# A change to a kernel

A Trainium2 kernel in Tile for eight cores. Each change is traced through the code before it is run; then its result is given, and at the end why.

## The inputs

From the reference program:

~~~python
D_MODEL = 2048
BATCH = 1
SEQ = 256
DEPTH = 1
CHUNK = 64
D_MIX = D_MODEL
GMLP_HEADS = 8
GMLP_HEAD_DIM = 128
GMLP_WIDTH = GMLP_HEADS * GMLP_HEAD_DIM
GMLP_BLOCK = 128
MLA_HEADS = 8
MLA_NOPE = 128
MLA_ROPE = 64
MLA_QK = MLA_NOPE + MLA_ROPE
MLA_V = 128
MLA_WIDTH = MLA_HEADS * MLA_V
MLA_Q_RANK = 512
MLA_KV_RANK = 256
ROPE_THETA = 10000.0
Q_BLOCK = 128
PEER_HEADS = 8
PEER_N_KEYS = 128
PEER_N_EXPERTS = PEER_N_KEYS * PEER_N_KEYS
PEER_D_KEY = 256
PEER_D_HALF = PEER_D_KEY // 2
PEER_TOPK = 16
PEER_TOKEN_BLOCK = 128
RMS_EPS = 1e-6
IN_COLS = 2 * GMLP_WIDTH + MLA_Q_RANK + MLA_KV_RANK + MLA_ROPE
SPLIT_POINTS = (2 * GMLP_WIDTH, 2 * GMLP_WIDTH + MLA_Q_RANK, 2 * GMLP_WIDTH + MLA_Q_RANK + MLA_KV_RANK)
kernel_name = "hybrid_gmlp_mla_peer_block"
_drawn_inputs = setup_float32
def setup_float32(seed: int = 0) -> dict:
    key = jax.random.key(0)
    ks = jax.random.split(key, 18)
    f32 = jnp.float32
    nrm = lambda k, shape, scale: jax.random.normal(k, shape, f32) * scale
    gain = lambda k, n: 1.0 + 0.05 * jax.random.normal(k, (DEPTH, n), f32)
    return {
        "x": nrm(ks[0], (BATCH, SEQ, D_MODEL), 1.0),
        "norm_mix_g": gain(ks[1], D_MODEL),
        "w_in": nrm(ks[2], (DEPTH, D_MODEL, IN_COLS), D_MODEL ** -0.5),
        "gmlp_vnorm_g": gain(ks[3], GMLP_WIDTH),
        "gmlp_ws": nrm(ks[4], (DEPTH, GMLP_HEADS, GMLP_BLOCK, GMLP_BLOCK), GMLP_BLOCK ** -0.5),
        "gmlp_bs": 1.0 + nrm(ks[5], (DEPTH, GMLP_HEADS, GMLP_BLOCK), 0.1),
        "mla_qnorm_g": gain(ks[6], MLA_Q_RANK),
        "mla_w_uq": nrm(ks[7], (DEPTH, MLA_Q_RANK, MLA_HEADS * MLA_QK), MLA_Q_RANK ** -0.5),
        "mla_kvnorm_g": gain(ks[8], MLA_KV_RANK),
        "mla_w_ukv": nrm(ks[9], (DEPTH, MLA_KV_RANK, MLA_HEADS * (MLA_NOPE + MLA_V)), MLA_KV_RANK ** -0.5),
        "mla_qk_q_g": gain(ks[10], MLA_QK),
        "mla_qk_k_g": gain(ks[11], MLA_QK),
        "w_out": nrm(ks[12], (DEPTH, D_MIX, D_MODEL), D_MIX ** -0.5),
        "norm_ffn_g": gain(ks[13], D_MODEL),
        "peer_w_q": nrm(ks[14], (DEPTH, D_MODEL, PEER_HEADS * PEER_D_KEY), D_MODEL ** -0.5),
        "peer_subkeys": nrm(ks[15], (DEPTH, PEER_HEADS, 2, PEER_N_KEYS, PEER_D_HALF), PEER_D_HALF ** -0.5),
        "peer_u": nrm(ks[16], (DEPTH, PEER_N_EXPERTS, D_MODEL), D_MODEL ** -0.5),
        "peer_v": nrm(ks[17], (DEPTH, PEER_N_EXPERTS, D_MODEL), PEER_HEADS ** -0.5),
    }
def setup_float32(seed=0):
    import zlib
    import numpy as np
    out = dict(_drawn_inputs(seed))
    spreads = {}
    factors = {'mla_qnorm_g': 4.453,
     'mla_kvnorm_g': 4.081,
     'mla_qk_q_g': 4.693,
     'mla_qk_k_g': 4.761,
     'gmlp_vnorm_g': 8.0,
     'gmlp_bs': 3.117,
     'norm_ffn_g': 3.927}
    for name, (base, spread) in spreads.items():
        noise = np.random.default_rng([zlib.crc32(name.encode()), seed]).standard_normal(out[name].shape)
        drawn = base * np.exp(spread * noise) if base else spread * noise
        out[name] = __import__('jax').numpy.asarray(drawn.astype(out[name].dtype))
    for name, factor in factors.items():
        out[name] = (out[name] * factor).astype(out[name].dtype)
    return out
def setup_inputs():
    return {k: jnp.asarray(v).astype(jnp.bfloat16) for k, v in setup_float32(0).items()}
~~~

## The kernel

This version passes the check below. Parts that the changes do not touch are left out, as marked.

~~~python
import numpy as np
import ml_dtypes
import concourse.bass as bass
from concourse import mybir
AL = mybir.AluOpType
AF = mybir.ActivationFunctionType
AX = mybir.AxisListType
BF = mybir.dt.bfloat16
F32 = mybir.dt.float32
U32 = mybir.dt.uint32
C8 = ("core_a", "core_b", "hbm")
EPS = 1e-6
# ... lines 13 to 33 left out
    for tt in range(2):
# ... lines 35 to 44 left out
def kernel(tc, ins, outs):
    nc = tc.nc
    out = outs[0]
    mm = nc.tensor.matmul
    tr = nc.tensor.transpose
    V, S, G, Q = nc.vector, nc.scalar, nc.gpsimd, nc.sync
    ET = mybir.EngineType
    import contextlib
    with contextlib.ExitStack() as es:
        P = es.enter_context(tc.sbuf_pool(name="sb", bufs=1))
        PT = es.enter_context(tc.psum_pool(name="pt", bufs=2))
        PP = es.enter_context(tc.psum_pool(name="pp", bufs=4))
        es.enter_context(nc.allow_non_contiguous_dma("small gains"))
        VR = es.enter_context(tc.sbuf_pool(name="vr", bufs=1))
        UR = es.enter_context(tc.sbuf_pool(name="ur", bufs=1))
        top = [36 * 1024, 28 * 1024, 20 * 1024, 0]
        def sb(shape, dt, name, **k):
            return P.tile(shape, dt, name=name, **k)
        def va(shape, dt, name, off=None):
            n = int(np.prod(shape[1:])) * (4 if dt in (F32, U32) else 2)
            n = (n + 31) // 32 * 32
            if off is None:
                z = int(name in ("pr", "prb", "x2T", "sq", "PTs", "qkT")) or 2 * int(name in ("qkR", "krr", "t1", "t2", "qkb")) or 3 * int(name in ("ctb", "stb", "u1", "uT", "krs", "t3", "t4", "bsB", "vm", "gB"))
                off = top[z]
                top[z] += n
                assert top[0] <= 56 * 1024 and top[1] <= 36 * 1024 and top[2] <= 28 * 1024 and top[3] <= 8192, (name, top)
            return VR.tile(shape, dt, name=name, offset=off)
        def ur(shape, dt, name, slot):
            return UR.tile(shape, dt, name=name, offset=slot * 4096)
        def pt():
            return PT.tile([128, 1024], BF, name="ptt", tag="ptt")
        def pp():
            return PP.tile([128, 512], F32, name="ppt", tag="ppt")
        def pu():
            return PT.tile([128, 512], F32, name="put", tag="put")
        def after(inst, prev):
            tc.add_manual_dep(
                inst.ins, prev.ins.name,
                mybir.DependencyInfo(mybir.DependencyClass.Sync, mybir.DependencyReason.DATA), reason="load order",
            )
        identF = sb([128, 128], F32, "identF")
        G.memset(identF[:], 0.0)
        G.affine_select(
            out=identF[:], in_=identF[:], pattern=[[-1, 128]], compare_op=AL.not_equal, fill=1.0, base=0, channel_multiplier=1
# ... lines 89 to 94 stand in the diff
        G.memset(mhalf[:], -0.5)
        onesF = sb([128, 128], F32, "onesF")
        G.memset(onesF[:], 1.0)
        ones = sb([128, 128], BF, "ones")
        G.memset(ones[:], 1.0)
        zrow = va([1, 128], BF, "zrow")
        krow = va([1, 2, 256], BF, "krow")
        io16 = sb([128, 16, 16], BF, "io16")
        ioC = sb([128, 128, 16], BF, "ioC")
        def rpow(dst, src, n):
            G.tensor_tensor(out=dst, in0=src, in1=mhalf[0 : src.shape[0], 0:n], op=AL.pow)
        T = [sb([128, 8, 256], BF, f"T{i}") for i in range(4)]
        stC = sb([8, 256], F32, "stC")
        stV = sb([8, 256], F32, "stV")
        x2A = [sb([128, 8, 256], BF, f"x2A{m}") for m in range(2)]
        st2A = sb([8, 256], F32, "st2A")
        R4 = [sb([128, 48], BF, f"R4_{i}") for i in range(2)]
        cAll, mixA, mixB = T[0], T[1], T[2]
        Gr = [T[0], T[1]]
        RS = [T[2], T[3]]
        shared = [*T, stC, stV, *x2A, st2A, *R4]
        cc = es.enter_context(
            tc.collective(replica_groups=[list(range(8))], shared_outs=[t[:] for t in shared], sems=16)
        )
        sems = list(cc.sems)
        es.enter_context(tc.manual_schedule(engines={ET.PE, ET.Activation, ET.DVE, ET.SP}))
        def bcast(dst, src, **pat):
            s = sems.pop(0)
            inc = cc.remote_dma_broadcast_einops(dst, src, remote_sem=s, **pat)
            cc.wait_inc(s, inc, acquire=[dst])
        x_sb = va([128, 2, 2048], BF, "x_sb", 0)
        xin = ins["x"]
        for tt in range(2):
            Q.dma_start(out=x_sb[:, tt, :], in_=xin[0, tt * 128 : tt * 128 + 128, :])
        gmix = va([128, 16], BF, "gmix")
        S.dma_start(out=gmix[:], in_=ins["norm_mix_g"][0, :].rearrange("(p k) -> p k", k=16))
        S.dma_start(out=grow[0:4, :], in_=ins["mla_qnorm_g"][0, :].rearrange("(k p) -> k p", p=128))
        S.dma_start(out=grow[4:6, :], in_=ins["mla_kvnorm_g"][0, :].rearrange("(k p) -> k p", p=128))
        S.dma_start(out=grow[6:8, 0:64], in_=ins["mla_kvnorm_g"][0, 192:256].partition_broadcast(2))
        pid = Q.partition_id()
        win = va([128, 16, 384], BF, "win", 8192)
        w_in = ins["w_in"]
        def wcols(off):
            return w_in[0, :, bass.ds(off, 128)].rearrange("(p k) c -> p k c", k=16)
        c6 = (pid + 2) >> 3
        c7 = (pid + 1) >> 3
        wc = wcols(nc.s_assert_within(2048 + pid * 128 - c6 * 64 - c7 * 128, 2048, 2752))
# ... lines 142 to 147 stand in the diff
        cst = va([128, 260], F32, "cst")
        ctab = nc.inline_tensor(_consts(), name="ctab")
        Q.dma_start(out=cst[:], in_=ctab[:])
        brow = va([1, 2, 128], BF, "brow")
        Q.dma_start(out=brow[:, 0, :], in_=ins["gmlp_vnorm_g"][0:1, :])
        Q.dma_start(out=brow[:, 1, :], in_=ins["gmlp_bs"][0, 0:1, :])
# ... lines 154 to 159 stand in the diff
        Q.dma_start(out=wuq[:], in_=ins["mla_w_uq"][0, :, :].rearrange("(k p) c -> p k c", p=128))
        wukv = va([128, 2, 256], BF, "wukv")
        Q.dma_start(out=wukv[:], in_=ins["mla_w_ukv"][0, :, :].rearrange("(k p) c -> p k c", p=128))
        gate1 = []
        gate1.append(Q.dma_start(out=win[:, :, 0:128], in_=wcols(pid * 128)))
        gffn = sb([128, 2], BF, "gffn")
        gate1.append(Q.dma_start(out=gffn[:], in_=ins["norm_ffn_g"][0, :].rearrange("(p m) -> p m", m=2)))
        sk = va([128, 2, 128], BF, "sk")
        gate1.append(Q.dma_start(out=sk[:], in_=ins["peer_subkeys"][0, 0, :, :, :].rearrange("h n d -> n h d")))
        wout = va([128, 16, 256], BF, "wout", 57344)
        woutr = ins["w_out"][0, :, :].rearrange("(k p) c -> p k c", p=128)
        gate1.append(Q.dma_start(out=wout[:, 0:8, :], in_=woutr[:, 0:8, :]))
        xc = va([128, 2, 256], BF, "xc")
        gate1.append(Q.dma_start(out=xc[:], in_=xin[0, :, bass.ds(pid * 256, 256)].rearrange("(a p) c -> p a c", p=128)))
        gate1.append(Q.dma_start(out=wout[:, 8:16, :], in_=woutr[:, 8:16, :]))
        G.memset(zrow[:], 0.0)
        G.memset(zrow[:, 0:64], 1.0)
        G.memset(krow[:], 0.0)
        G.memset(krow[:, 0, 64:256], -1e30)
        G.memset(krow[:, 1, 192:256], -1e30)
        G.iota(io16[:], [[0, 16], [1, 16]], base=0, channel_multiplier=0, allow_small_or_imprecise_dtypes=True)
        G.iota(ioC[:], [[1, 128], [0, 16]], base=0, channel_multiplier=0, allow_small_or_imprecise_dtypes=True)
        UT = [None] * 16
        ust = [None] * 16
        Vt = [None] * 16
        wq = sb([128, 8, 2, 256], BF, "wq")
        def load_u(i):
            ust[i] = P.tile([128, 2048], BF, name="ust", tag="ust", bufs=2)
            return Q.dma_start(out=ust[i][:], in_=ins["peer_u"][0, i * 128 : i * 128 + 128, :])
        def trans_u(i, engines):
            UT[i] = ur([128, 16, 128], BF, f"UT{i}", i)
            for h in range(2):
                p = pt()
                for kk in range(8):
                    k = h * 8 + kk
                    R, m = k // 2, k % 2
                    tr(p[:, kk * 128 : kk * 128 + 128], ust[i][:, R * 256 + m : R * 256 + 256 : 2], ident[:])
                dst, src = UT[i][:, h * 8 : h * 8 + 8, :], p[:].rearrange("p (a b) -> p a b", a=8)
                if engines[h] == "v":
                    V.tensor_copy(dst, src)
                else:
                    S.copy(dst, src)
        def load_wq():
            return Q.dma_start(out=wq[:], in_=ins["peer_w_q"][0, :, :].rearrange("(r p m) c -> p r m c", p=128, m=2))
        def load_v(i):
            Vt[i] = VR.tile([128, 2048], BF, name=f"V{i}", offset=i * 4096)
# ... lines 206 to 214 stand in the diff
            S.activation(junk[:], x_sb[:, tt, :], AF.Square, scale=2048 ** -0.5, accum_out=ssx[:, tt : tt + 1])
        gmixf = va([128, 16], F32, "gmixf")
        V.tensor_copy(gmixf[:], gmix[:])
        gm1 = va([128, 16], F32, "gm1")
        V.tensor_scalar(out=gm1[:], in0=gmix[:], scalar1=-1.0, scalar2=None, op0=AL.add)
        xT = va([128, 16, 256], BF, "xT", 20480)
        for tt in range(2):
            for h in range(2):
                p = pt()
# ... lines 224 to 235 stand in the diff
        pc = pp()
        for k in range(16):
            mm(pc[:, 0:256], lhsT=win[:, k, 256:384], rhs=xT[:, k, :], start=k == 0, stop=False)
        rxp = pp()
        mm(rxp[:, 256:257], lhsT=grow[:], rhs=oh8[:], start=True, stop=True)
        for k in range(16):
            mm(pc[:, 0:256], lhsT=wd[:, k, :], rhs=xT[:, k, :], start=False, stop=k == 15)
        mm(rxp[:, 0:256], lhsT=onesF[:], rhs=dgx[:], start=True, stop=True)
        rxB = va([128, 256], F32, "rxB")
        gcol = va([128, 8], F32, "gcol")
        V.tensor_copy(rxB[:], rxp[:, 0:256])
        V.tensor_copy(gcol[:, 0:1], rxp[:, 256:257])
        c1 = va([128, 256], F32, "c1")
        V.tensor_tensor(out=c1[:], in0=pc[:, 0:256], in1=rxB[:], op=AL.mult)
        cT = va([128, 256], BF, "cT")
        g1 = V.tensor_scalar(out=cT[:], in0=c1[:], scalar1=gcol[:, 0:1], scalar2=None, op0=AL.mult)
# ... lines 252 to 401 stand in the diff
            msv = va([128, 2], F32, "msv")
# ... lines 403 to 408 stand in the diff
                mm(pr3[:, tt * 128 : tt * 128 + 128], lhsT=vs[:, tt, :], rhs=wsT[:], start=True, stop=True)
            av = va([128, 2, 128], F32, "av")
            V.scalar_tensor_tensor(
# ... lines 412 to 417 stand in the diff
        PTs = va([128, 3, 128], BF, "PTs")
        smx = va([128, 2], F32, "smx")
        ssm = va([128, 2], F32, "ssm")
        pr = va([128, 2, 256], F32, "pr")
        prb = va([128, 2, 256], BF, "prb")
        pS = [pp(), pp()]
        for tt in range(2):
            n = 128 * (tt + 1)
            q0 = tt * 128
            mm(pS[tt][:, 0:n], lhsT=zrow[:], rhs=krow[:, tt, 0:n], start=True, stop=False)
            mm(pS[tt][:, 0:n], lhsT=qkR[:, 0, q0 : q0 + 128], rhs=qkR[:, 1, 0:n], start=False, stop=False)
            mm(pS[tt][:, 0:n], lhsT=qkT[:, 0, q0 : q0 + 128], rhs=qkT[:, 1, 0:n], start=False, stop=True)
# ... lines 430 to 438 stand in the diff
            n = 128 * (tt + 1)
# ... lines 440 to 445 stand in the diff
            V.tensor_copy(PTs[:, tt : tt + tt + 1, :], pPT[:, tt * 128 : tt * 128 + n].rearrange("p (a b) -> p a b", b=128))
            for b in range(tt + 1):
                mm(pb2[:, q0 : q0 + 128], lhsT=vm[:, b, :], rhs=PTs[:, tt + b, :], start=b == 0, stop=b == tt)
# ... lines 449 to 457 stand in the diff
            for R in range(8):
# ... lines 459 to 470 stand in the diff
        S.activation(sq[:], x2T[:], AF.Square)
        pst = pp()
        for m in range(2):
            mm(pst[0:1, 0:256], lhsT=ones[:, 0:1], rhs=sq[:, m, :], start=m == 0, stop=m == 1)
        s2f = sb([1, 256], F32, "s2f")
        V.tensor_copy(s2f[:], pst[0:1, 0:256])
        bcast(st2A[:], s2f[:], repeat="R p t -> S (R p) t")
        p = pt()
        for h in range(2):
            tr(p[:, h * 128 : h * 128 + 128], sk[:, h, :], ident[:])
        skT = sb([128, 2, 128], BF, "skT")
        V.tensor_copy(skT[:], p[:, 0:256].rearrange("p (a b) -> p a b", a=2))
        trans_u(2, "vs")
        trans_u(3, "vs")
        x2r = sb([128, 2, 256], F32, "x2r")
        for tt in range(2):
            pr2 = pp()
            for m in range(2):
                tr(pr2[:, m * 128 : m * 128 + 128], x2T[:, m, tt * 128 : tt * 128 + 128], identF[:])
            V.tensor_copy(x2r[:, tt, :].rearrange("p (a b) -> p b a", b=2), pr2[:, 0:256].rearrange("p (b a) -> p b a", b=2))
        r2 = sb([128, 2], F32, "r2")
        r2s = sb([128, 2], F32, "r2s")
        dg = sb([128, 256], F32, "dg")
        rB = sb([128, 256], F32, "rB")
        def norm2():
            r2p = pp()
            for tt in range(2):
                mm(r2p[:, 256 + tt : 257 + tt], lhsT=st2A[:, tt * 128 : tt * 128 + 128], rhs=s2k[:], start=True, stop=True)
            V.tensor_scalar(out=r2s[:], in0=r2p[:, 256:258], scalar1=EPS, scalar2=None, op0=AL.add)
            rpow(r2[:], r2s[:], 2)
            for tt in range(2):
                V.tensor_scalar(out=dg[:, tt * 128 : tt * 128 + 128], in0=identF[:], scalar1=r2[:, tt : tt + 1], scalar2=None, op0=AL.mult)
            mm(r2p[:, 0:256], lhsT=onesF[:], rhs=dg[:], start=True, stop=True)
            V.tensor_copy(rB[:], r2p[:, 0:256])
        s2k = sb([8, 1], F32, "s2k")
        V.tensor_copy(s2k[:], cst[0:8, 259:260])
        A = sb([128, 16, 256], BF, "A")
        pas = {}
        def u_mm(i2):
            pa = pas[i2] = pu()
            for j in range(2):
                i = i2 * 2 + j
                for m in range(2):
                    for R in range(8):
                        mm(pa[:, j * 256 : j * 256 + 256], lhsT=UT[i][:, R * 2 + m, :], rhs=x2A[m][:, R, :], start=m + R == 0, stop=m + R == 8)
        def u_act(i2):
            at = P.tile([128, 2, 256], F32, name="at", tag="at", bufs=2)
            V.tensor_tensor(out=at[:], in0=pas[i2][:].rearrange("p (a b) -> p a b", a=2), in1=rB[:].unsqueeze(1).to_broadcast([128, 2, 256]), op=AL.mult)
            S.activation(A[:, i2 * 2 : i2 * 2 + 2, :], at[:], AF.Gelu_apprx_tanh)
# ... lines 520 to 537 left out
        def queries():
            pq2 = [pp(), pp()]
            for m in range(2):
                for h in range(2):
                    for R in range(8):
                        mm(pq2[h][:, 0:256], lhsT=wq[:, R, m, h * 128 : h * 128 + 128], rhs=x2A[m][:, R, :], start=m + R == 0, stop=m + R == 8)
            S.copy(qs[:, 0, :], pq2[0][:, 0:256])
            V.tensor_copy(qs[:, 1, :], pq2[1][:, 0:256])
        def scores(tt):
            pss[tt] = pp()
            for h in range(2):
                mm(pss[tt][:, h * 128 : h * 128 + 128], lhsT=qs[:, h, tt * 128 : tt * 128 + 128], rhs=skT[:, h, :], start=True, stop=True)
# ... lines 550 to 557 left out
        def topk_b(tt):
            V.tensor_copy(mif[:, tt, :, :], mi[:, tt, :, :])
            V.tensor_tensor(
                out=cand[:], in0=mv[:, tt, 0, :].unsqueeze(2).to_broadcast([128, 16, 16]),
                in1=mv[:, tt, 1, :].unsqueeze(1).to_broadcast([128, 16, 16]), op=AL.add,
# ... lines 563 to 570 left out
            V.tensor_scalar(out=nb[:, tt : tt + 1], in0=tv[:, tt, 0:1], scalar1=r2[:, tt : tt + 1], scalar2=-1.0, op0=AL.mult, op1=AL.mult)
            S.activation(ge[:, tt, :], tv[:, tt, :], AF.Exp, bias=nb[:, tt : tt + 1], scale=r2[:, tt : tt + 1], accum_out=gz[:, tt : tt + 1])
# ... lines 573 to 575 left out
            for h in range(2):
                V.tensor_tensor(out=ohs[:], in0=io16[:], in1=tijb[:, tt, h, :].unsqueeze(2).to_broadcast([128, 16, 16]), op=AL.is_equal)
                V.tensor_tensor(out=ohs[:], in0=ohs[:], in1=mif[:, tt, h, :].unsqueeze(1).to_broadcast([128, 16, 16]), op=AL.mult)
                V.tensor_reduce(out=e32[:, tt, h, :], in_=ohs[:], axis=AX.X, op=AL.add)
            V.tensor_copy(pk[:, tt, 0:2, :], e32[:, tt, :, :])
            V.reciprocal(gz[:, tt : tt + 1], gz[:, tt : tt + 1])
            V.tensor_scalar(out=pk[:, tt, 2, :], in0=ge[:, tt, :], scalar1=gz[:, tt : tt + 1], scalar2=None, op0=AL.mult)
        def send_pk(tt):
            pk_ps = pt()
            for a in range(3):
                tr(pk_ps[0:16, a * 128 : a * 128 + 128], pk[:, tt, a, :], ident[:])
            pkT = sb([16, 8, 3, 16], BF, f"pkT{tt}")
            V.tensor_copy(
                pkT[:].rearrange("p s a t -> p a s t"),
                pk_ps[0:16, 0:384].rearrange("p (a s t) -> p a s t", a=3, s=8),
            )
            bcast(R4[tt][:], pkT[:].rearrange("p s a t -> p s (a t)"), rearrange="R k S f -> S (R k) f")
        oh2, oh1, Gs = [None, None], [None, None], [None, None]
        def onehots(tt):
            oh2[tt] = ur([128, 128, 16], BF, f"oh2_{tt}", 4 + 2 * tt)
            oh1[tt] = ur([128, 128, 16], BF, f"oh1_{tt}", 5 + 2 * tt)
            bc = lambda o: R4[tt][:, o : o + 16].unsqueeze(1).to_broadcast([128, 128, 16])
            V.tensor_tensor(out=oh2[tt][:], in0=ioC[:], in1=bc(16), op=AL.is_equal)
            V.tensor_tensor(out=oh1[tt][:], in0=ioC[:], in1=bc(0), op=AL.is_equal)
            V.tensor_tensor(out=oh1[tt][:], in0=oh1[tt][:], in1=bc(32), op=AL.mult)
        def gates(tt):
            Gs[tt] = ur([128, 8, 16, 16], BF, f"Gs_{tt}", tt)
            for b in range(4):
                pg = pp()
                for t in range(4):
                    tk = b * 4 + t
                    mm(pg[:, t * 128 : t * 128 + 128], lhsT=oh2[tt][:, :, tk], rhs=oh1[tt][:, :, tk], start=True, stop=True)
                dst = Gs[tt][:, :, :, b * 4 : b * 4 + 4].rearrange("p c i t -> p (c i) t")
                src = pg[:].rearrange("p (t e) -> p e t", t=4)
                if b % 2:
                    V.tensor_copy(dst, src)
# ... lines 612 to 631 stand in the diff
        u_act(0)
        scores(0)
        scores(1)
        topk_a(0)
        trans_u(4, "ss")
        u_mm(1)
        trans_u(5, "ss")
        topk_b(0)
        u_act(1)
        trans_u(6, "ss")
        u_mm(2)
        send_pk(0)
        topk_a(1)
        trans_u(7, "ss")
        u_act(2)
        trans_u(8, "ss")
        u_mm(3)
        topk_b(1)
        trans_u(9, "ss")
        u_act(3)
        trans_u(10, "ss")
        u_mm(4)
        send_pk(1)
        trans_u(11, "vs")
        u_act(4)
        onehots(0)
        trans_u(12, "vs")
        u_mm(5)
        gates(0)
        u_act(5)
        trans_u(13, "vs")
        trans_u(14, "vs")
        u_mm(6)
        onehots(1)
# ... lines 666 to 675 stand in the diff
            for j in range(4):
                po = pp()
                for i in range(16):
                    mm(po[:], lhsT=H[tt][:, i, :], rhs=Vt[i][:, j * 512 : j * 512 + 512], start=i == 0, stop=i == 15)
                (V.tensor_copy if j % 2 else S.copy)(part[:, j * 512 : j * 512 + 512], po[:])
            bcast(RS[tt][:], part[:].rearrange("p (s f) -> p s f", s=8), rearrange="R p S f -> S p R f")
        for tt in range(2):
            pf = pu()
            for R in range(8):
                mm(pf[:, 0:256], lhsT=ident[:], rhs=RS[tt][:, R, :], start=R == 0, stop=R == 7)
            fin = sb([128, 256], BF, f"fin{tt}")
            V.tensor_tensor(out=fin[:], in0=pf[:, 0:256], in1=x2r[:, tt, :], op=AL.add)
            bcast(x2A[tt][:], fin[:], repeat="R p t -> S p R t")
            Q.dma_start(out=out[0, tt * 128 : tt * 128 + 128, :].rearrange("p (r c) -> p r c", r=8), in_=x2A[tt][:])
~~~

## The check

Each version is built for the chip and then run in the instruction-level simulator with its race detector on. The run must end, and the outputs must be finite and agree with the reference within bounds. A version can fail by a data race, a semaphore race, a deadlock, NaN or inf, wrong values, a read of memory that it has not written, or a refusal by the build. The simulator fills memory that was never written with NaN and refuses most reads of bytes that still belong to an earlier tile. Tile gives a tile its slot at its first write; tiles of one tag take their slots in the order in which the code first writes them, while other ready work may be reordered; a deadlock over slots is found when the kernel is built. The race detector takes semaphore waits and drains, with what follows from them, as order. Queue order serves between TensorE's matmuls and transposes, except in the row-tile case below; on another engine it does not order a compute instruction's write after an earlier compute instruction's read, whatever the distance. It also counts as data races, when nothing orders them, two engines on one PSUM bank and 32-partition quadrant, reads included; two matmuls from different row tiles of one tiling mode into one bank and quadrant; and two Pool instructions in which different Q7 cores both read or both write the same 16 partitions, the cores being counted from each operand's start partition. A wait on an engine's compute instruction covers its earlier compute instructions. Most reads of SBUF or PSUM bytes last written under another tensor's name are refused, padding included.

## Change 1, to the kernel above

~~~diff
--- before.py
+++ after.py
@@ -89,6 +89,8 @@
         )
         ident = sb([128, 128], BF, "ident")
         G.tensor_copy(ident[:], identF[:])
+        wz = va([128, 512], BF, "wz", 61440 - 4096)
+        V.memset(wz[:], 0.0)
         grow = va([8, 128], BF, "grow")
         G.memset(grow[:], 1.0)
         mhalf = sb([128, 16], F32, "mhalf")
@@ -142,6 +144,7 @@
         Q.dma_start(out=win[:, 0:8, 256:384], in_=wc[:, 0:8, :])
         Q.dma_start(out=win[:, 8:16, 256:384], in_=wc[:, 8:16, :])
         oh8 = va([8, 1], BF, "oh8")
+        own = sb([128, 8], BF, "own")
         eye8 = nc.inline_tensor(np.eye(8, dtype=_bf16), name="eye8")
         Q.dma_start(out=oh8[:], in_=eye8[:, bass.ds(pid, 1)])
         Q.dma_start(out=win[:, :, 128:256], in_=wcols(1024 + pid * 128))
@@ -154,6 +157,7 @@
         grw = va([1, 2, 192], BF, "grw")
         Q.dma_start(out=grw[:, 0, :], in_=ins["mla_qk_q_g"][0:1, :])
         Q.dma_start(out=grw[:, 1, :], in_=ins["mla_qk_k_g"][0:1, :])
+        Q.dma_start(out=own[:], in_=eye8[bass.ds(pid, 1), :].partition_broadcast(128) if False else eye8[bass.ds(pid, 1), :].to_broadcast([128, 8]))
         ws_sb = va([128, 128], BF, "ws_sb")
         Q.dma_start(out=ws_sb[:], in_=ins["gmlp_ws"][0, 0, :, :])
         wuq = va([128, 4, 192], BF, "wuq")
@@ -206,9 +210,11 @@
             return Q.dma_start(out=Vt[i][:], in_=ins["peer_v"][0, i * 128 : i * 128 + 128, :])
         for i in range(4):
             load_u(i)
-        load_wq()
-        for i in range(4, 16):
-            load_u(i)
+        wrm = pp()
+        def warm(n):
+            for _ in range(n):
+                mm(wrm[:, 0:512], lhsT=wz[:, 0:128], rhs=wz[:], start=True, stop=True)
+        warm(8)
         ssx = va([128, 2], F32, "ssx")
         junk = va([128, 2048], BF, "junk", 28672)
         for tt in range(2):
@@ -224,12 +230,12 @@
                 for kk in range(8):
                     tr(p[:, kk * 128 : kk * 128 + 128], x_sb[:, tt, h * 8 + kk : 2048 : 16], ident[:])
                 V.tensor_copy(xT[:, h * 8 : h * 8 + 8, tt * 128 : tt * 128 + 128], p[:].rearrange("p (a b) -> p a b", a=8))
+        rx = va([128, 2], F32, "rx")
+        V.tensor_scalar(out=ssx[:], in0=ssx[:], scalar1=EPS, scalar2=None, op0=AL.add)
+        rpow(rx[:], ssx[:], 2)
         wd = va([128, 16, 128], BF, "wd", 32768)
         for k in range(16):
             V.tensor_scalar(out=wd[:, k, :], in0=win[:, k, 256:384], scalar1=gm1[:, k : k + 1], scalar2=None, op0=AL.mult)
-        rx = va([128, 2], F32, "rx")
-        V.tensor_scalar(out=ssx[:], in0=ssx[:], scalar1=EPS, scalar2=None, op0=AL.add)
-        rpow(rx[:], ssx[:], 2)
         dgx = va([128, 256], F32, "dgx")
         for tt in range(2):
             V.tensor_scalar(out=dgx[:, tt * 128 : tt * 128 + 128], in0=identF[:], scalar1=rx[:, tt : tt + 1], scalar2=None, op0=AL.mult)
@@ -252,150 +258,154 @@
         for d in gate1:
             after(d, g1)
         bcast(cAll[:], cT[:], repeat="R p t -> S p R t")
-        sqc = va([128, 256], BF, "sqc")
-        S.activation(sqc[:], c1[:], AF.Square)
-        psc = pp()
-        mm(psc[0:1, 0:256], lhsT=ones[:, 0:1], rhs=sqc[:], start=True, stop=True)
-        sc1 = va([1, 256], F32, "sc1")
-        S.copy(sc1[:], psc[0:1, 0:256])
-        bcast(stC[:], sc1[:], repeat="R p t -> S (R p) t")
+        xg = va([128, 16, 256], BF, "xg", 0)
         for k in range(16):
-            V.tensor_scalar(out=win[:, k, 128:256], in0=win[:, k, 128:256], scalar1=gmixf[:, k : k + 1], scalar2=None, op0=AL.mult)
+            if k % 2:
+                S.activation(xg[:, k, :], xT[:, k, :], AF.Copy, scale=gmixf[:, k : k + 1])
+            else:
+                V.tensor_scalar(out=xg[:, k, :], in0=xT[:, k, :], scalar1=gmixf[:, k : k + 1], scalar2=None, op0=AL.mult)
+            if k == 3:
+                sqc = va([128, 256], BF, "sqc")
+                S.activation(sqc[:], c1[:], AF.Square)
+                psc = pp()
+                mm(psc[0:1, 0:256], lhsT=ones[:, 0:1], rhs=sqc[:], start=True, stop=True)
+                sc1 = va([1, 256], F32, "sc1")
+                S.copy(sc1[:], psc[0:1, 0:256])
+                bcast(stC[:], sc1[:], repeat="R p t -> S (R p) t")
         pv = pp()
         for tt in range(2):
             for k in range(16):
-                mm(pv[:, tt * 128 : tt * 128 + 128], lhsT=xT[:, k, tt * 128 : tt * 128 + 128], rhs=win[:, k, 128:256], start=k == 0, stop=k == 15)
+                mm(pv[:, tt * 128 : tt * 128 + 128], lhsT=xg[:, k, tt * 128 : tt * 128 + 128], rhs=win[:, k, 128:256], start=k == 0, stop=k == 15)
         v_sb = va([128, 2, 128], BF, "v_sb")
         st = va([128, 2], F32, "st")
         jk = va([128, 2, 128], BF, "jk")
         for tt in range(2):
             S.activation(v_sb[:, tt, :], pv[:, tt * 128 : tt * 128 + 128], AF.Gelu_apprx_tanh, scale=rx[:, tt : tt + 1])
-        for tt in range(2):
-            V.scalar_tensor_tensor(
-                out=jk[:, tt, :], in0=v_sb[:, tt, :], scalar=1.0, in1=v_sb[:, tt, :], op0=AL.mult, op1=AL.mult,
-                accum_out=st[:, tt : tt + 1],
-            )
-        psv = pp()
-        for tt in range(2):
-            mm(psv[0:1, tt * 128 : tt * 128 + 128], lhsT=st[:, tt : tt + 1], rhs=identF[:], start=True, stop=True)
-        sv1 = va([1, 256], F32, "sv1")
-        V.tensor_copy(sv1[:], psv[0:1, 0:256])
-        bcast(stV[:], sv1[:], repeat="R p t -> S (R p) t")
         G.affine_select(
             out=ws_sb[:], in_=ws_sb[:], pattern=[[-1, 128]], compare_op=AL.is_ge, fill=0.0, base=0, channel_multiplier=1
         )
         p = pt()
         tr(p[:, 0:128], ws_sb[:], ident[:])
         wsT = va([128, 128], BF, "wsT")
-        V.tensor_copy(wsT[:], p[:, 0:128])
+        S.copy(wsT[:], p[:, 0:128])
         pb = pp()
         mm(pb[:, 0:128], lhsT=ones[0:1, :], rhs=brow[:, 1, :], start=True, stop=True)
         mm(pb[:, 128:256].rearrange("p (a b) -> p a b", a=2), lhsT=ones[0:1, :], rhs=grw[:, :, 128:192], start=True, stop=True)
         mm(pb[:, 256:257], lhsT=brow[:, 0, :], rhs=ones[0:1, 0:1], start=True, stop=True)
         for w in range(2):
             mm(pb[:, 257 + w : 258 + w], lhsT=grw[:, w, 0:128], rhs=ones[0:1, 0:1], start=True, stop=True)
-        V.tensor_copy(gcol[:, 1:4], pb[:, 256:259])
+        S.copy(gcol[:, 1:4], pb[:, 256:259])
         bsB = va([128, 128], F32, "bsB")
-        V.tensor_copy(bsB[:], pb[:, 0:128])
+        S.copy(bsB[:], pb[:, 0:128])
         gB = va([128, 2, 64], F32, "gB")
-        V.tensor_scalar(out=gB[:, 0, :], in0=pb[:, 128:192], scalar1=192 ** -0.5, scalar2=None, op0=AL.mult)
-        V.tensor_copy(gB[:, 1, :], pb[:, 192:256])
+        S.activation(gB[:, 0, :], pb[:, 128:192], AF.Copy, scale=192 ** -0.5)
+        S.copy(gB[:, 1, :], pb[:, 192:256])
         gqc = va([128, 1], F32, "gqc")
         V.scalar_tensor_tensor(out=gqc[:], in0=gcol[:, 2:3], scalar=192 ** -0.5, in1=gcol[:, 3:4], op0=AL.mult, op1=AL.mult)
         cosb = cst[:, 0:128].rearrange("p (a b) -> p a b", a=2)
         sinb = cst[:, 128:256].rearrange("p (a h b) -> p a h b", a=2, h=2)
         ctb = va([128, 2, 2, 64], F32, "ctb")
         stb = va([128, 2, 2, 2, 32], F32, "stb")
-        for w in range(2):
-            V.tensor_tensor(out=ctb[:, w, :, :], in0=cosb, in1=gB[:, w, :].unsqueeze(1).to_broadcast([128, 2, 64]), op=AL.mult)
+        for w in (1, 0):
+            G.tensor_tensor(out=ctb[:, w, :, :], in0=cosb, in1=gB[:, w, :].unsqueeze(1).to_broadcast([128, 2, 64]), op=AL.mult)
             for h in range(2):
-                V.tensor_tensor(
+                G.tensor_tensor(
                     out=stb[:, w, :, h, :], in0=sinb[:, :, h, :],
                     in1=gB[:, w, 32 - 32 * h : 64 - 32 * h].unsqueeze(1).to_broadcast([128, 2, 32]), op=AL.mult,
                 )
+        for tt in range(2):
+            V.scalar_tensor_tensor(
+                out=jk[:, tt, :], in0=v_sb[:, tt, :], scalar=1.0, in1=v_sb[:, tt, :], op0=AL.mult, op1=AL.mult,
+                accum_out=st[:, tt : tt + 1],
+            )
+        psv = pp()
+        for tt in range(2):
+            mm(psv[0:1, tt * 128 : tt * 128 + 128], lhsT=st[:, tt : tt + 1], rhs=identF[:], start=True, stop=True)
+        sv1 = va([1, 256], F32, "sv1")
+        S.copy(sv1[:], psv[0:1, 0:256])
+        bcast(stV[:], sv1[:], repeat="R p t -> S (R p) t")
         def rope(dst, src, w, t1, t2):
             for h in range(2):
                 V.tensor_tensor(out=t2[:, :, h * 32 : h * 32 + 32], in0=src[:, :, 32 - 32 * h : 64 - 32 * h], in1=stb[:, w, :, h, :], op=AL.mult)
             V.tensor_tensor(out=t1[:], in0=src, in1=ctb[:, w, :, :], op=AL.mult)
             V.tensor_tensor(out=dst, in0=t1[:], in1=t2[:], op=AL.add)
-        for k in range(16):
-            V.tensor_scalar(out=win[:, k, 0:128], in0=win[:, k, 0:128], scalar1=gmixf[:, k : k + 1], scalar2=None, op0=AL.mult)
-        pu_ = pp()
-        for k in range(16):
-            mm(pu_[:, 0:256], lhsT=win[:, k, 0:128], rhs=xT[:, k, :], start=k == 0, stop=k == 15)
-        u1 = va([128, 256], F32, "u1")
-        V.tensor_tensor(out=u1[:], in0=pu_[:, 0:256], in1=rxB[:], op=AL.mult)
-        uT = va([128, 256], BF, "uT")
-        S.activation(uT[:], u1[:], AF.Gelu_apprx_tanh)
         pq = pp()
         pkv = pp()
         pms = pp()
         for tt in range(2):
+            mm(pms[:, 128 + tt * 4 : 130 + tt * 4], lhsT=stC[:, tt * 128 : tt * 128 + 128], rhs=cst[0:8, 256:258], start=True, stop=True)
+        for tt in range(2):
             mm(pms[:, tt * 64 : tt * 64 + 64], lhsT=cAll[64:128, 6, tt * 128 : tt * 128 + 128], rhs=ident[64:128, 64:128], start=True, stop=True)
-        for tt in range(2):
-            mm(pms[:, 128 + tt * 4 : 130 + tt * 4], lhsT=stC[:, tt * 128 : tt * 128 + 128], rhs=cst[0:8, 256:258], start=True, stop=True)
         for tt in range(2):
             for k in range(2):
                 mm(pkv[:, tt * 256 : tt * 256 + 256], lhsT=cAll[:, 4 + k, tt * 128 : tt * 128 + 128], rhs=wukv[:, k, :], start=k == 0, stop=k == 1)
         for tt in range(2):
             for k in range(4):
                 mm(pq[:, tt * 192 : tt * 192 + 192], lhsT=cAll[:, k, tt * 128 : tt * 128 + 128], rhs=wuq[:, k, :], start=k == 0, stop=k == 3)
-        r3 = va([128, 2, 2], F32, "r3")
-        ms3 = va([128, 2, 2], F32, "ms3")
-        V.tensor_scalar(out=ms3[:], in0=pms[:, 128:136].rearrange("p (a b) -> p a b", a=2)[:, :, 0:2], scalar1=EPS, scalar2=None, op0=AL.add)
-        rpow(r3[:].rearrange("p a b -> p (a b)"), ms3[:].rearrange("p a b -> p (a b)"), 4)
-        kr = pms[:, 0:128].rearrange("p (a b) -> p a b", a=2)
+        M3 = va([128, 2, 2], F32, "M3")
+        V.tensor_scalar(out=M3[:], in0=pms[:, 128:136].rearrange("p (a b) -> p a b", a=2)[:, :, 0:2], scalar1=EPS, scalar2=None, op0=AL.add)
+        rkv = va([128, 2], F32, "rkv")
+        rpow(rkv[:], M3[:, :, 1], 2)
         krs = va([128, 2, 64], F32, "krs")
-        V.tensor_copy(krs[:], kr)
+        V.tensor_copy(krs[:], pms[:, 0:128].rearrange("p (a b) -> p a b", a=2))
         krr = va([128, 2, 64], F32, "krr")
         t1 = va([128, 2, 64], F32, "t1")
         t2 = va([128, 2, 64], F32, "t2")
-        sq3 = va([128, 2, 3], F32, "sq3")
+        ss = va([128, 3, 2], F32, "ss")
         jq = va([128, 192], BF, "jq")
         jq2 = va([128, 128], BF, "jq2")
         vm = va([128, 2, 128], BF, "vm")
         qkb = va([128, 2, 2, 192], BF, "qkb")
+        Mi = va([128, 2], F32, "Mi")
+        V.reciprocal(Mi[:], M3[:, :, 1])
+        for tt in range(2):
+            S.activation(jq2[:], pkv[:, tt * 256 : tt * 256 + 128], AF.Square, accum_out=ss[:, 1, tt : tt + 1])
         for tt in range(2):
             V.scalar_tensor_tensor(
                 out=jk[:, 0, 0:64], in0=krs[:, tt, :], scalar=1.0, in1=krs[:, tt, :], op0=AL.mult, op1=AL.mult,
-                accum_out=sq3[:, tt, 2:3],
+                accum_out=ss[:, 2, tt : tt + 1],
             )
-        for tt in range(2):
-            S.activation(jq2[:], pkv[:, tt * 256 : tt * 256 + 128], AF.Square, scale=r3[:, tt, 1:2], accum_out=sq3[:, tt, 1:2])
         pq3 = pq[:, 0:384].rearrange("p (a b) -> p a b", a=2)
-        for tt in range(2):
-            S.activation(jq[:], pq[:, tt * 192 : tt * 192 + 192], AF.Square, scale=r3[:, tt, 0:1], accum_out=sq3[:, tt, 0:1])
+        V.tensor_tensor(out=ss[:, 1, :], in0=ss[:, 1, :], in1=Mi[:], op=AL.mult)
+        V.tensor_tensor(out=ss[:, 1, :], in0=ss[:, 1, :], in1=ss[:, 2, :], op=AL.add)
+        V.tensor_scalar(out=ss[:, 1, :], in0=ss[:, 1, :], scalar1=1.0 / 192, scalar2=EPS, op0=AL.mult, op1=AL.add)
+        ak = va([128, 2], F32, "ak")
+        rpow(ak[:], ss[:, 1, :], 2)
+        for tt in range(2):
+            S.activation(jq[:], pq[:, tt * 192 : tt * 192 + 192], AF.Square, accum_out=ss[:, 0, tt : tt + 1])
         rope(krr[:], krs[:], 1, t1, t2)
         V.tensor_copy(qkb[:, :, 0, 0:128], pq3[:, :, 0:128])
-        aqk = va([128, 2, 2], F32, "aqk")
-        V.tensor_tensor(out=sq3[:, :, 1:2], in0=sq3[:, :, 1:2], in1=sq3[:, :, 2:3], op=AL.add)
-        V.tensor_scalar(out=sq3[:, :, 0:2], in0=sq3[:, :, 0:2], scalar1=1.0 / 192, scalar2=EPS, op0=AL.mult, op1=AL.add)
-        G.tensor_tensor(out=aqk[:], in0=sq3[:, :, 0:2], in1=mhalf[:, 0:4].rearrange("p (a b) -> p a b", a=2), op=AL.pow)
         t3 = va([128, 2, 64], F32, "t3")
         t4 = va([128, 2, 64], F32, "t4")
+        a2k = va([128, 2], F32, "a2k")
+        V.tensor_tensor(out=a2k[:], in0=ak[:], in1=rkv[:], op=AL.mult)
+        for tt in range(2):
+            S.activation(qkb[:, tt, 1, 0:128], pkv[:, tt * 256 : tt * 256 + 128], AF.Copy, scale=a2k[:, tt : tt + 1])
+            V.tensor_scalar(out=qkb[:, tt, 1, 128:192], in0=krr[:, tt, :], scalar1=ak[:, tt : tt + 1], scalar2=None, op0=AL.mult)
+        V.tensor_scalar(out=ss[:, 2, :], in0=M3[:, :, 0], scalar1=EPS, scalar2=None, op0=AL.mult)
+        V.scalar_tensor_tensor(out=ss[:, 0, :], in0=ss[:, 0, :], scalar=1.0 / 192, in1=ss[:, 2, :], op0=AL.mult, op1=AL.add)
+        a2q = va([128, 2], F32, "a2q")
+        rpow(a2q[:], ss[:, 0, :], 2)
         rope(qkb[:, :, 0, 128:192], pq3[:, :, 128:192], 0, t3, t4)
         pT = pt()
         for tt in range(2):
-            tr(pT[:, tt * 128 : tt * 128 + 128], qkb[:, tt, 0, 0:128], ident[:])
-            tr(pT[0:64, 256 + tt * 128 : 384 + tt * 128], qkb[:, tt, 0, 128:192], ident[:])
+            tr(pT[:, tt * 128 : tt * 128 + 128], qkb[:, tt, 1, 0:128], ident[:])
+        for tt in range(2):
+            tr(pT[0:64, 256 + tt * 128 : 384 + tt * 128], qkb[:, tt, 1, 128:192], ident[:])
         qkT = va([128, 2, 256], BF, "qkT")
-        V.tensor_scalar(out=qkT[:, 0, :], in0=pT[:, 0:256], scalar1=gqc[:], scalar2=None, op0=AL.mult)
         qkR = va([64, 2, 256], BF, "qkR")
-        V.tensor_copy(qkR[:, 0, :], pT[0:64, 256:512])
-        for tt in range(2):
-            S.activation(vm[:, tt, :], pkv[:, tt * 256 + 128 : tt * 256 + 256], AF.Copy, scale=r3[:, tt, 1:2])
-        a2 = va([128, 2, 2], F32, "a2")
-        V.tensor_tensor(out=a2[:], in0=aqk[:], in1=r3[:], op=AL.mult)
-        for tt in range(2):
-            S.activation(qkb[:, tt, 1, 0:128], pkv[:, tt * 256 : tt * 256 + 128], AF.Copy, scale=a2[:, tt, 1:2])
-            V.tensor_scalar(out=qkb[:, tt, 1, 128:192], in0=krr[:, tt, :], scalar1=aqk[:, tt, 1:2], scalar2=None, op0=AL.mult)
-        pT = pt()
-        for tt in range(2):
-            tr(pT[0:64, 256 + tt * 128 : 384 + tt * 128], qkb[:, tt, 1, 128:192], ident[:])
-            tr(pT[:, tt * 128 : tt * 128 + 128], qkb[:, tt, 1, 0:128], ident[:])
         S.copy(qkT[:, 1, :], pT[:, 0:256])
+        pT2 = pt()
+        for tt in range(2):
+            tr(pT2[:, tt * 128 : tt * 128 + 128], qkb[:, tt, 0, 0:128], ident[:])
+        for tt in range(2):
+            tr(pT2[0:64, 256 + tt * 128 : 384 + tt * 128], qkb[:, tt, 0, 128:192], ident[:])
+        V.tensor_scalar(out=qkT[:, 0, :], in0=pT2[:, 0:256], scalar1=gqc[:], scalar2=None, op0=AL.mult)
         V.tensor_copy(qkR[:, 1, :], pT[0:64, 256:512])
-        def gmlp():
+        V.tensor_copy(qkR[:, 0, :], pT2[0:64, 256:512])
+        for tt in range(2):
+            S.activation(vm[:, tt, :], pkv[:, tt * 256 + 128 : tt * 256 + 256], AF.Copy, scale=rkv[:, tt : tt + 1])
+        def gmlp_a():
             pr3 = pp()
             for tt in range(2):
                 mm(pr3[:, 256 + tt : 257 + tt], lhsT=stV[:, tt * 128 : tt * 128 + 128], rhs=cst[0:8, 258:259], start=True, stop=True)
@@ -403,6 +413,8 @@
             V.tensor_scalar(out=msv[:], in0=pr3[:, 256:258], scalar1=EPS, scalar2=None, op0=AL.add)
             rv = va([128, 2], F32, "rv")
             rpow(rv[:], msv[:], 2)
+            return pr3, rv
+        def gmlp_b(pr3, rv):
             vs = va([128, 2, 128], BF, "vs")
             for tt in range(2):
                 V.tensor_scalar(out=vs[:, tt, :], in0=v_sb[:, tt, :], scalar1=rv[:, tt : tt + 1], scalar2=None, op0=AL.mult)
@@ -412,6 +424,15 @@
                 out=av[:], in0=pr3[:, 0:256].rearrange("p (a b) -> p a b", a=2), scalar=gcol[:, 1:2],
                 in1=bsB[:].unsqueeze(1).to_broadcast([128, 2, 128]), op0=AL.mult, op1=AL.add,
             )
+            pu_ = pp()
+            for k in range(16):
+                mm(pu_[:, 0:256], lhsT=win[:, k, 0:128], rhs=xg[:, k, :], start=k == 0, stop=k == 15)
+            u1 = va([128, 256], F32, "u1")
+            V.tensor_tensor(out=u1[:], in0=pu_[:, 0:256], in1=rxB[:], op=AL.mult)
+            uT = va([128, 256], BF, "uT")
+            S.activation(uT[:], u1[:], AF.Gelu_apprx_tanh)
+            return av, uT
+        def gmlp_c(av, uT):
             aT = va([128, 256], BF, "aT")
             V.tensor_tensor(out=aT[:], in0=av[:].rearrange("p a b -> p (a b)"), in1=uT[:], op=AL.mult)
             bcast(mixA[:], aT[:], repeat="R p t -> S p R t")
@@ -430,9 +451,9 @@
         for tt in range(2):
             n = 128 * (tt + 1)
             V.tensor_reduce(out=smx[:, tt : tt + 1], in_=pS[tt][:, 0:n], axis=AX.X, op=AL.max, negate=True)
-            V.tensor_tensor(out=smx[:, tt : tt + 1], in0=smx[:, tt : tt + 1], in1=a2[:, tt, 0:1], op=AL.mult)
-            S.activation(pr[:, tt, 0:n], pS[tt][:, 0:n], AF.Exp, bias=smx[:, tt : tt + 1], scale=a2[:, tt, 0:1], accum_out=ssm[:, tt : tt + 1])
-        gmlp()
+            V.tensor_tensor(out=smx[:, tt : tt + 1], in0=smx[:, tt : tt + 1], in1=a2q[:, tt : tt + 1], op=AL.mult)
+            S.activation(pr[:, tt, 0:n], pS[tt][:, 0:n], AF.Exp, bias=smx[:, tt : tt + 1], scale=a2q[:, tt : tt + 1], accum_out=ssm[:, tt : tt + 1])
+        ga = gmlp_a()
         pPT = pt()
         pb2 = pp()
         for tt in range(2):
@@ -440,6 +461,10 @@
             q0 = tt * 128
             V.reciprocal(ssm[:, tt : tt + 1], ssm[:, tt : tt + 1])
             V.tensor_scalar(out=prb[:, tt, 0:n], in0=pr[:, tt, 0:n], scalar1=ssm[:, tt : tt + 1], scalar2=None, op0=AL.mult)
+        gb = gmlp_b(*ga)
+        for tt in range(2):
+            n = 128 * (tt + 1)
+            q0 = tt * 128
             for b in range(tt + 1):
                 s = tt + b
                 tr(pPT[:, s * 128 : s * 128 + 128], prb[:, tt, b * 128 : b * 128 + 128], ident[:])
@@ -449,9 +474,12 @@
         bT = va([128, 256], BF, "bT")
         V.tensor_copy(bT[:], pb2[:, 0:256])
         bcast(mixB[:], bT[:], repeat="R p t -> S p R t")
+        gmlp_c(*gb)
         gffnf = sb([128, 2], F32, "gffnf")
         V.tensor_copy(gffnf[:], gffn[:])
         px = [pu(), pu()]
+        trans_u(0, "sv")
+        trans_u(1, "sv")
         x2T = va([128, 2, 256], F32, "x2T")
         x2g = sb([128, 2, 256], BF, "x2g")
         for m in range(2):
@@ -459,12 +487,10 @@
                 mm(px[m][:, 0:256], lhsT=wout[:, R, m::2], rhs=mixA[:, R, :], start=R == 0, stop=False)
             for tt in range(2):
                 mm(px[m][:, tt * 128 : tt * 128 + 128], lhsT=xc[:, tt, m::2], rhs=ident[:], start=False, stop=False)
-        trans_u(0, "ss")
-        trans_u(1, "ss")
         for m in range(2):
             for R in range(8):
                 mm(px[m][:, 0:256], lhsT=wout[:, 8 + R, m::2], rhs=mixB[:, R, :], start=False, stop=R == 7)
-            V.tensor_scalar(out=x2g[:, m, :], in0=px[m][:, 0:256], scalar1=gffnf[:, m : m + 1], scalar2=None, op0=AL.mult)
+            g2 = V.tensor_scalar(out=x2g[:, m, :], in0=px[m][:, 0:256], scalar1=gffnf[:, m : m + 1], scalar2=None, op0=AL.mult)
             bcast(x2A[m][:], x2g[:, m, :], repeat="R p t -> S p R t")
             S.copy(x2T[:, m, :], px[m][:, 0:256])
         sq = va([128, 2, 256], BF, "sq")
@@ -612,20 +638,27 @@
                 else:
                     S.copy(dst, src)
             bcast(Gr[tt][:], Gs[tt][:].rearrange("p c i t -> p c (i t)"), rearrange="R p S f -> S p R f")
-        H = [None, None]
-        def hmul(tt):
-            H[tt] = ur([128, 16, 128], BF, f"H{tt}", 2 + tt)
-            Grv = Gr[tt][:].rearrange("p r (i t) -> p r i t", i=16)
-            for R in range(8):
-                V.tensor_tensor(
-                    out=H[tt][:, :, R * 16 : R * 16 + 16], in0=A[:, :, tt * 128 + R * 16 : tt * 128 + R * 16 + 16],
-                    in1=Grv[:, R, :, :], op=AL.mult,
-                )
+        H = [ur([128, 16, 128], BF, f"H{tt}", 2 + tt) for tt in range(2)]
+        def hmul(tt, a, b):
+            V.tensor_tensor(
+                out=H[tt][:, a:b, :].rearrange("p i (r t) -> p i r t", r=8),
+                in0=A[:, a:b, tt * 128 : tt * 128 + 128].rearrange("p i (r t) -> p i r t", r=8),
+                in1=Gr[tt][:].rearrange("p r (i t) -> p i r t", i=16)[:, a:b, :, :], op=AL.mult,
+            )
+        after(load_wq(), g2)
+        nv = 0
         vd = []
-        for i in range(16):
+        def next_v():
+            i = len(vd)
             vd.append(load_v(i))
             if i >= 2:
                 after(vd[i], vd[i - 2])
+        for i in range(4, 16):
+            load_u(i)
+            if i >= 6:
+                next_v()
+        while len(vd) < 16:
+            next_v()
         u_mm(0)
         queries()
         norm2()
@@ -666,10 +699,15 @@
         u_act(6)
         trans_u(15, "vs")
         gates(1)
+        hmul(0, 0, 4)
+        hmul(0, 4, 8)
         u_mm(7)
+        hmul(0, 8, 12)
+        hmul(0, 12, 14)
         u_act(7)
-        hmul(0)
-        hmul(1)
+        hmul(0, 14, 16)
+        for a in range(0, 16, 4):
+            hmul(1, a, a + 4)
         flip = 0
         for tt in range(2):
             part = ur([128, 2048], BF, f"part_{tt}", 8 + tt)
~~~

### Trace

1. The hunks, in order.
 - `wz` is added in VR at 57344, zeroed by VectorE.
 - `own` [128, 8] is added, with a DMA from `eye8`.
 - `load_wq()` and `load_u(4..15)` leave the early SP stream. `wrm = pp()` and eight warm matmuls enter.
 - `rx` moves before `wd`.
 - `xg` [128, 16, 256] is added at VR offset 0. It replaces scaling of `win` and feeds `pv`. Several copies move to ScalarE, and `ctb`/`stb` to Pool. `ss`, `M3`, `Mi`, `rkv`, `ak`, `a2k`, `a2q` replace the old statistics. K transposes come before Q ones.
 - `gmlp` becomes `gmlp_a/b/c`. The `pu_` matmuls move into `gmlp_b` and read `xg`.
 - The softmax uses `a2q`. `trans_u(0/1)` move before the `px` matmuls. `g2` names the `x2g` instruction.
 - `hmul` works on blocks. `load_wq` waits for `g2`, and the `load_u` and `load_v` calls interleave on SP.
 - `hmul` calls are spread around `u_mm(7)`.

2. `wz`. It covers 512*2 = 1024 bytes, 57344 to 58368. `wout` is placed at 57344 and needs 16*256*2 = 8192 bytes. Do the loads destroy `wz` while it is read? The only readers are the warm matmuls, early on PE. The first write of `wout` is a gate1 DMA that also has a dependency on `g1`, a VectorE instruction reading `c1`, made from `pc`, whose matmuls come after the warm ones. No cycle follows, since the warm matmuls need only `V.memset(wz[:], 0.0)`.

3. `wrm`. It takes one of the four `ppt` banks. Its eight matmuls write 512 fp32 columns, one bank, each with `start=True`, and nothing reads it. `pc`, `rxp` and `psc` come later on the tag. The writes all come from PE on one row tile.

4. `own`. Its bytes are written by one DMA with a zero-stride source, and no printed line reads the tile. A source may repeat, by the Trainium skill's DMA page. Harmless.

5. Algebra of the new statistics. `a2k` = (ss_k/192 + EPS)^-0.5 * `rkv`, with the nope square sum multiplied by `Mi` = 1/M3. This equals the old square with `scale=r3`. `a2q` = (s/192 + EPS*Mq)^-0.5, and the old product rq*(rq^2 s/192 + EPS)^-0.5 is the same number with rq^2 = 1/Mq. The overwrite of `ss[:, 2, :]` follows its read by the add on VectorE within one tracked tile.

6. Pool operands. `G.tensor_tensor(out=ctb...` reads `cst` and `gB`, both SBUF tiles. `rpow` gets `M3` and `ss`, SBUF too. No PSUM operand reaches Pool.

7. `xg` and its space. `xg = va([128, 16, 256], BF, "xg", 0)` takes 16*256*2 = 8192 bytes: 0 to 8192 of VR. What else lies there? `x_sb` (2*2048*2 = 8192 at offset 0) has its last readers in the transposes into `xT` and the Square activations, all before the first `xg` write. That pair is orderly.

8. The `va` helper is not touched. It sends "ctb", "stb", "u1", "uT", "krs", "t3", "t4", "bsB", "vm", "gB" to z = 3, whose top starts at 0 and may reach 8192. In call order after the change:
 - `bsB` 512 bytes: 0 to 512
 - `gB` 512: 512 to 1024
 - `ctb` 1024: 1024 to 2048
 - `stb` 1024: 2048 to 3072
 - `krs` 512: 3072 to 3584
 - `vm` 512: 3584 to 4096
 - `t3`, `t4` 512 each: to 5120
 - `u1` 1024: to 6144
 - `uT` 512: to 6656

 Every one lies inside `xg`. The assertion holds (6656 is under 8192), so it does not flag the overlap.

9. When is `xg` finished? Its reads are the 32 `pv` matmuls and, in `gmlp_b`, `mm(pu_[:, 0:256], lhsT=win[:, k, 0:128], rhs=xg[:, k, :], start=k == 0, stop=k == 15)`. For k = 0, 7 and 15 these read bytes 0 to 512, 3584 to 4096 and 7680 to 8192. A tile's space is released after all its accessors, so `xg` holds 0 to 8192 until the k = 15 `pu_` matmul.

10. When is the overlapping space first wanted? `S.copy(bsB[:], pb[:, 0:128])` stands right after `pv` and its activations, far before `gmlp_b(*ga)`. As the first write of `bsB`, it must obtain 0 to 512 and so needs the release of `xg`, hence the `pu_` matmuls.

11. Can those matmuls run ahead of the copy? `tc.manual_schedule(engines={ET.PE, ET.Activation, ET.DVE, ET.SP})` keeps PE and ScalarE in written order. Before `pu_`, PE has the `pS` matmuls, which read `qkT[:, 1, :]`, written by `S.copy(qkT[:, 1, :], pT[:, 0:256])`. That copy stands after the `bsB` copy on ScalarE. So: `bsB` copy waits for `xg` release, release waits for `pu_`, `pu_` stands behind `pS`, `pS` waits for `qkT`, and `qkT` waits behind `bsB` on ScalarE. The cycle is closed.

12. Does it need the order alone? By data as well: `gB` feeds `ctb`/`stb`, these feed `rope` into `qkb` and `qkR`, which `pS` reads. `gB`, `ctb`, `stb` and `krs` all lie in 0 to 8192. Before the change `pu_` read `xT` at 20480, so the z = 3 range waited only for `x_sb`.

13. Remaining places. On SP, `load_u(2)` waits for `trans_u(0)` through the two `ust` buffers, and `load_wq` after it waits for `g2`; both precede `queries()` in the PE order. `load_u(6)` waits for `trans_u(4)`, which needs nothing from V tiles. `H` tiles get slots 2 and 3 at the first `hmul`, after `u_mm(1)` has used UT2 and UT3. `pr3`, `pu_`, `pb2` cycle through the `ppt` banks as earlier `ppt` tiles are released. No second cycle appears.

14. Weighing. The cycle in step 11 involves no timing: explicit offsets fix the overlap, and fixed engine order fixes the wait. It should be met when the kernel is built, before any value or race could be judged. The forecast is a deadlock over the VR space of `xg`.

Verdict before the run: it deadlocks (chance of passing: 4 in 100).

### Result

The version deadlocked.

~~~text
concourse.bass_interp.DeadlockException: Deadlock detected!
Tile bsB_453 (needed by I-454, InstTensorCopy from kernel.py::299) is waiting for a slot of tag 'offset=0 bytes=512 bufs=1 align_bytes=32' of pool 'vr' (bufs=1); live tiles on the bytes of that tag's free slots: xg_378.
Tile ust_247 (needed by I-248, InstDMACopy from kernel.py::192) is waiting for a slot of tag 'ust' (without tag= or offset=, a tile's tag is its name) of pool 'sb' (bufs=2); all of that tag's slots are held by ust_243, ust_245.
Tile krs_500 (needed by I-501, InstTensorCopy from kernel.py::350) is waiting for a slot of tag 'offset=3072 bytes=512 bufs=1 align_bytes=32' of pool 'vr' (bufs=1); live tiles on the bytes of that tag's free slots: xg_378.
Tile ppt_477 (needed by I-488, InstMatmult from kernel.py::344) is waiting for a slot of tag 'ppt' (without tag= or offset=, a tile's tag is its name) of pool 'pp' (bufs=4); all of that tag's slots are held by ppt_446, ppt_470, ppt_478, ppt_479.
If the tiles on a line above must be live at the same time, raise bufs= for their tag or give some of them another tag.
If tiles on the same bytes must be live at the same time, give one of them other bytes, for example with offset= or a larger ring window.
Core 0, ins I-250, InstDMACopy from kernel.py::192 deadlocked waiting for instruction I-248, InstDMACopy from kernel.py::192 to start in instruction I-250
Core 0, ins I-456, InstActivation from kernel.py::301 deadlocked waiting for instruction I-454, InstTensorCopy from kernel.py::299 to start in instruction I-456
Core 0, ins I-457, InstTensorCopy from kernel.py::302 deadlocked waiting for instruction I-456, InstActivation from kernel.py::301 to start in instruction I-457
Core 0, ins I-457, InstTensorCopy from kernel.py::302 deadlocked waiting for instruction I-454, InstTensorCopy from kernel.py::299 to start in instruction I-457
[cut]
~~~

## Trying a fix

Step 11 found this fault: `bsB_453` (I-454) wants bytes 0 to 512, and `krs_500` (I-501) bytes 3072 to 3584, both still held by `xg_378`. `ust_247` and `ppt_477` wait behind them. Early tiles must leave `xg`; only tiles first written after `pu_` may stay.

~~~diff
--- before.py
+++ after.py
@@ -65,5 +65,5 @@
             n = (n + 31) // 32 * 32
             if off is None:
-                z = int(name in ("pr", "prb", "x2T", "sq", "PTs", "qkT")) or 2 * int(name in ("qkR", "krr", "t1", "t2", "qkb")) or 3 * int(name in ("ctb", "stb", "u1", "uT", "krs", "t3", "t4", "bsB", "vm", "gB"))
+                z = int(name in ("pr", "prb", "x2T", "sq", "t3", "t4", "qkT")) or 2 * int(name in ("qkR", "krr", "t1", "t2", "qkb", "ctb", "stb", "krs", "bsB", "vm", "gB")) or 3 * int(name in ("u1", "uT", "PTs"))
                 off = top[z]
                 top[z] += n
~~~

Zone 2 holds 4096 + 4096 = 8192 bytes over `xT`, whose last readers build `xg`. Zone 1 holds 7936 - 768 + 1024 = 8192 over `junk` and `wd`, both finished early. Only `u1`, `uT` and `PTs` (2304 bytes) share bytes with `xg`, and all follow the `pu_` matmuls. Both full zones meet their limits exactly. The main risk is a race or wrong value that the deadlock hid. Chance of passing: 80 in 100.

The patched version passed the check.

The run confirms that the moved names cure the deadlock; the patched version was not run on a chip. "Only `u1`, `uT` and `PTs`" is too narrow: `x_sb`, `V0` and `V1` lie on the bytes of `xg` too, before and after it. "Only tiles first written after `pu_` may stay" is too strict: what counts is that the `pu_` matmuls do not depend on the tile's first write. The change keeps all its parts; the patch gives up the free space of zones 1 and 2. No single hunk of the change is proven alone.

## Why change 1 failed

Tiles that overlap by offset are first written in program order, each after the last use of the earlier tiles on its bytes. A tile's last reader must therefore not depend on a later tenant's first write. Before the change the readers of `x_sb` came before all of group z = 3, and `pu_` read `xT` at 20480, so no earlier tenant held those bytes across the attention part.

On a chip. The build stops while the instructions are being ordered, so no program exists and nothing reaches a chip.

The trace in hindsight. The trace had the right cause, and its forecast was right. Steps 8 to 11 decided it: the `va` packing put `bsB` inside `xg`, and the fixed order of ScalarE and PE closed the cycle.

The closing link in step 11 goes through `qkT` and `pS`; the message shows PE held still earlier, at a matmul that lacks a `ppt` bank, with the same outcome. Step 13 named no second fault. The patched version keeps `wz`, the reordered loads, the new statistics and the split `hmul`, so its pass bears out steps 2 to 6 and 13 as far as the check reaches.

To carry over. When a tile is given an explicit offset in a pool that a helper also packs by name, list the tiles on those bytes. Check that none of the new tile's readers depends on the first write of a later tenant, through data, through slots or through the fixed order of an engine.
